# A change to a kernel

A Trainium2 kernel in Tile for eight cores. Each change is traced through the code before it is run; then its result is given, and at the end why.

## The inputs

From the reference program:

~~~python
D_MODEL = 2048
BATCH = 1
SEQ = 256
DEPTH = 1
ATTN_WIDTH = D_MODEL // 2
ATTN_HEAD_DIM = 128
N_ATTN_HEADS = ATTN_WIDTH // ATTN_HEAD_DIM
SSM_WIDTH = D_MODEL - ATTN_WIDTH
SSM_HEAD_DIM = 64
N_SSM_HEADS = SSM_WIDTH // SSM_HEAD_DIM
N_SSM_GROUPS = 2
SSM_HEADS_PER_GROUP = N_SSM_HEADS // N_SSM_GROUPS
D_STATE = 128
SSM_CONV = 4
SSM_CHUNK = 256
SSM_CONV_CH = SSM_WIDTH + 2 * N_SSM_GROUPS * D_STATE
MOBA_BLOCK = 256
MOBA_TOPK = 3
MOBA_Q_CHUNK = 32
REL_BUCKETS = 32
REL_MAX_DIST = 128
FFN_DIM = 5632
FFN_CONV = 3
IN_COLS = 3 * ATTN_WIDTH + 2 * SSM_WIDTH + 2 * N_SSM_GROUPS * D_STATE + N_SSM_HEADS
EPS = 1e-6
kernel_name = 'hymba_moba_ssd_convffn_adaln'
_drawn_inputs = setup_float32
def setup_float32(seed: int = 0) -> dict:
    key = jax.random.key(0)
    ks = jax.random.split(key, 24)
    f32 = jnp.float32
    nrm = lambda k, shape, sc: jax.random.normal(k, shape, f32) * sc
    dt0 = jnp.exp(jax.random.uniform(ks[10], (DEPTH, N_SSM_HEADS), f32)
                  * (math.log(0.1) - math.log(0.001)) + math.log(0.001))
    return {
        'x': nrm(ks[0], (BATCH, SEQ, D_MODEL), 1.0),
        'c': nrm(ks[1], (BATCH, D_MODEL), 1.0),
        'w_ada': nrm(ks[2], (DEPTH, D_MODEL, 6 * D_MODEL), 0.5 * D_MODEL ** -0.5),
        'b_ada': nrm(ks[3], (DEPTH, 6 * D_MODEL), 0.01),
        'norm_mix_g': 1.0 + nrm(ks[4], (DEPTH, D_MODEL), 0.05),
        'w_in': nrm(ks[5], (DEPTH, D_MODEL, IN_COLS), D_MODEL ** -0.5),
        'rel_bias': nrm(ks[6], (REL_BUCKETS, N_ATTN_HEADS), 0.2),
        'attn_norm_g': 1.0 + nrm(ks[7], (DEPTH, ATTN_WIDTH), 0.05),
        'conv_ssm_w': nrm(ks[8], (DEPTH, SSM_CONV, SSM_CONV_CH), SSM_CONV ** -0.5),
        'conv_ssm_b': nrm(ks[9], (DEPTH, SSM_CONV_CH), 0.01),
        'dt_bias': dt0 + jnp.log(-jnp.expm1(-dt0)),
        'a_log': jnp.log(jax.random.uniform(ks[11], (DEPTH, N_SSM_HEADS), f32, 1.0, 16.0)),
        'd_skip': 1.0 + nrm(ks[12], (DEPTH, N_SSM_HEADS), 0.1),
        'ssm_norm_g': 1.0 + nrm(ks[13], (DEPTH, SSM_WIDTH), 0.05),
        'w_out': nrm(ks[14], (DEPTH, ATTN_WIDTH + SSM_WIDTH, D_MODEL), (ATTN_WIDTH + SSM_WIDTH) ** -0.5),
        'norm_ffn_g': 1.0 + nrm(ks[15], (DEPTH, D_MODEL), 0.05),
        'w_up': nrm(ks[16], (DEPTH, D_MODEL, 2 * FFN_DIM), D_MODEL ** -0.5),
        'conv_ffn_w': nrm(ks[17], (DEPTH, FFN_CONV, 2 * FFN_DIM), FFN_CONV ** -0.5),
        'conv_ffn_b': nrm(ks[18], (DEPTH, 2 * FFN_DIM), 0.01),
        'w_down': nrm(ks[19], (DEPTH, FFN_DIM, D_MODEL), FFN_DIM ** -0.5),
        'final_norm_g': 1.0 + nrm(ks[20], (D_MODEL,), 0.05),
    }
def setup_float32(seed=0):
    import zlib
    import numpy as np
    out = dict(_drawn_inputs(seed))
    spreads = {}
    factors = {'b_ada': 3.818,
     'norm_mix_g': 3.261,
     'rel_bias': 2.914,
     'attn_norm_g': 5.412,
     'conv_ssm_b': 21.467,
     'd_skip': 111.785,
     'ssm_norm_g': 4.974,
     'norm_ffn_g': 3.674,
     'conv_ffn_b': 8.0}
    for name, (base, spread) in spreads.items():
        noise = np.random.default_rng([zlib.crc32(name.encode()), seed]).standard_normal(out[name].shape)
        drawn = base * np.exp(spread * noise) if base else spread * noise
        out[name] = __import__('jax').numpy.asarray(drawn.astype(out[name].dtype))
    for name, factor in factors.items():
        out[name] = (out[name] * factor).astype(out[name].dtype)
    return out
def setup_inputs():
    return {k: jnp.asarray(v).astype(jnp.bfloat16) for k, v in setup_float32(0).items()}
~~~

## The kernel

This version passes the check below. Parts that the changes do not touch are left out, as marked.

~~~python
import math
import ml_dtypes
import numpy as np
import concourse.bass as bass
from concourse import mybir
BF = mybir.dt.bfloat16
F32 = mybir.dt.float32
AF = mybir.ActivationFunctionType
OP = mybir.AluOpType
AX = mybir.AxisListType
ET = mybir.EngineType
NEG = -1.0e30
EPS = 1e-6
D = 2048
S = 256
KT = 16
FF = 5632
FS = 704
GROUPS = [list(range(8))]
def input_shard_spec():
    c8 = ("core_a", "core_b", "hbm")
    c4 = ("core_b", "hbm")
# ... lines 23 to 37 left out
    ident = np.eye(128, dtype=np.float32)
    flip = np.ascontiguousarray(ident[::-1])
    ones = np.ones((128, 128), np.float32)
    upper = (i[:, None] <= i[None, :]).astype(np.float32)
    big = np.concatenate([ident, flip, upper, ones, upper], axis=1)
    hot = np.zeros((33, 384), np.float32)
# ... lines 44 to 62 left out
def kernel(tc, ins, outs):
# ... lines 64 to 68 left out
    u_d = nc.dram_tensor("u_scratch", [2, 384], BF)
    x, c = ins["x"], ins["c"]
    w_ada, w_in, w_up = ins["w_ada"], ins["w_in"], ins["w_up"]
    w_out, w_down = ins["w_out"], ins["w_down"]
    pid = nc.partition_id()
    sync_dep = mybir.DependencyInfo(mybir.DependencyClass.Sync, mybir.DependencyReason.DATA)
# ... lines 75 to 78 left out
    ):
        cnt = [0]
        def T(shape, dt=BF, name=None, tag=None, **kw):
            cnt[0] += 1
            nm = name or f"t{cnt[0]}"
            return sb.tile(shape, dt, name=nm, tag=tag or nm, **kw)
        def PS(dt=F32, name=None):
            cnt[0] += 1
            return psp.tile([128, 512 if dt == F32 else 1024], dt, name=name or f"p{cnt[0]}", tag="bank")
        dn = [accp.tile([128, 512], F32, name=f"dn{i}") for i in range(2)]
        def busy(n):
            for _ in range(n):
                nc.tensor.matmul(dn[1][:, 0:512], ident, big[:, 0:512], start=True, stop=True)
        weights = []
        def wload(out, in_, eng=None, depth=3):
            i = (eng or nc.sync).dma_start(out=out, in_=in_)
            if depth and len(weights) >= depth:
                tc.add_manual_dep(i.ins, weights[-depth].ins.name, sync_dep, reason="pace")
            weights.append(i)
            return i
# ... lines 99 to 102 left out
        ident = big[:, 0:128]
        flip = big[:, 128:256]
        upper = big[:, 256:384]
        ones = big[:, 384:512]
# ... lines 107 to 109 left out
        ada = {}
        def load_ada(kind, depth):
            t = T([128, KT, 256], name=f"ada{kind}", tag="ada", bufs=3)
            for h in range(4):
                wload(t[:, 4 * h : 4 * h + 4, :], ada_src[:, 4 * h : 4 * h + 4, kind, bass.ds(pid * 256, 256)], depth=depth)
            ada[kind] = t
        x_sb = T([128, 2, D], name="x_sb", tag="x0")
# ... lines 117 to 126 left out
        nc.scalar.dma_start(out=rows1[14:16, :], in_=ins["norm_ffn_g"][0].rearrange("(i p) -> i p", p=128))
        a = pid // 4
        j4 = pid % 4
        g2 = j4 // 2
        w_in_t = w_in[0].rearrange("(k p) c -> p k c", p=128)
        win = T([128, KT, 768], name="win", tag="A")
        wdt = T([128, KT, 4], name="wdt")
        off = [
            pid * 256 + a * 2048,
            pid * 256 + a * 2048 + 1024,
            nc.s_assert_within((1 - a) * (j4 * 256) + a * (g2 * 128 + 3072) + 2048, 2048, 5248, skip_runtime_bounds_check_because="pid is in range(8)"),
            nc.s_assert_within((1 - a) * (j4 * 256) + a * (g2 * 128 + 3200) + 2176, 2176, 5504, skip_runtime_bounds_check_because="pid is in range(8)"),
        ]
        wid = [256, 256, 128, 128]
        pos = [0, 256, 512, 640]
        nc.gpsimd.dma_start(out=wdt[:], in_=w_in_t[:, :, bass.ds(j4 * 4 + 5632, 4)])
        for s_ in (0, 2, 3, 1):
            nh = wid[s_] // 64
            for h in range(nh):
                kk = KT // nh
                wload(
                    win[:, kk * h : kk * h + kk, pos[s_] : pos[s_] + wid[s_]],
                    w_in_t[:, kk * h : kk * h + kk, bass.ds(off[s_], wid[s_])],
                )
        hot = T([33, 384], name="hot")
        rel = T([33, 2], name="rel")
        nc.gpsimd.memset(rel[:], 1.0)
        nc.gpsimd.dma_start(out=hot[:], in_=hot_d[:, :])
        nc.gpsimd.dma_start(out=rel[0:32, :], in_=ins["rel_bias"][:, :])
        rows2 = T([24, 128], name="rows2")
        cw = ins["conv_ssm_w"][0]
        cb = ins["conv_ssm_b"]
        nc.gpsimd.dma_start(out=rows2[0:8, :], in_=cw[:, bass.ds(j4 * 256, 256)].rearrange("t (i p) -> t i p", p=128))
        nc.gpsimd.dma_start(out=rows2[8:12, :], in_=cw[:, bass.ds(g2 * 128 + 1024, 128)])
        nc.gpsimd.dma_start(out=rows2[12:16, :], in_=cw[:, bass.ds(g2 * 128 + 1280, 128)])
        nc.gpsimd.dma_start(out=rows2[16:18, :], in_=cb[0:1, bass.ds(j4 * 256, 256)].rearrange("o (i p) -> (o i) p", p=128))
        nc.gpsimd.dma_start(out=rows2[18:19, :], in_=cb[0:1, bass.ds(g2 * 128 + 1024, 128)])
        nc.gpsimd.dma_start(out=rows2[19:20, :], in_=cb[0:1, bass.ds(g2 * 128 + 1280, 128)])
        nc.gpsimd.dma_start(out=rows2[20:22, :], in_=ins["attn_norm_g"][0].rearrange("(i p) -> i p", p=128))
        nc.gpsimd.dma_start(out=rows2[22:24, :], in_=ins["ssm_norm_g"][0].rearrange("(i p) -> i p", p=128))
        hv = T([128, 3, 4], name="hv")
        for i, nm in enumerate(("dt_bias", "a_log", "d_skip")):
            nc.gpsimd.dma_start(out=hv[:, i, :], in_=bass.AP(ins[nm], 0, [[0, 128], [1, 4]]))
        xo = T([128, 2, 256], name="xo")
        nc.gpsimd.dma_start(out=xo[:], in_=x[0].rearrange("(i p) d -> p i d", p=128)[:, :, bass.ds(pid * 256, 256)])
        def columns(rows, n, name, dt=F32):
            p = PS(BF)
            nc.tensor.transpose(p[:, 0:n], rows[0:n, :], ident[0:n, 0:n])
            t = T([128, n], dt, name=name)
            nc.vector.tensor_copy(t[:], p[:, 0:n])
            return t
        def mod_dots(kind):
            p = PS()
            for i in range(2):
                for k in range(KT):
                    nc.tensor.matmul(p[:, i : i + 1], ada[kind][:, k, 128 * i : 128 * i + 128], sc[:, k : k + 1], start=(k == 0), stop=(k == KT - 1))
            return p
        def mod_vec(kind):
            p = mod_dots(kind)
            t = T([128, 2], F32, name=f"mod{kind}")
            nc.vector.tensor_tensor(t[:], p[:, 0:2], v1[:, 2 * kind : 2 * kind + 2], op=OP.add)
            return t
        def gather(dst, src, pattern):
            with tc.collective(replica_groups=GROUPS, shared_outs=[dst], sems=1) as cc:
                (recv,) = cc.sems
                inc = cc.remote_dma_broadcast_einops(dst, src, remote_sem=recv, repeat=pattern)
                cc.wait_inc(recv, inc, acquire=[dst])
        def gathers(*triples):
            with tc.collective(replica_groups=GROUPS, shared_outs=[t[0] for t in triples], sems=len(triples)) as cc:
                incs = [cc.remote_dma_broadcast_einops(d, s_, remote_sem=cc.sems[n], repeat=p_) for n, (d, s_, p_) in enumerate(triples)]
                for n, inc in enumerate(incs):
                    cc.wait_inc(cc.sems[n], inc, acquire=[triples[n][0]])
        sc = T([128, 16], name="sc")
        ce = T([128, 16], F32, name="ce")
        gs = T([128, 2, 2], F32, name="gs")
        gsa = T([128, 8, 2, 2], F32, name="gsa")
        junk = T([128, D], name="junk", tag="wo")
        junk2 = T([128, D], name="junk2", tag="ev3")
        ss = T([128, 2], F32, name="ss")
        rs = T([128, 2], F32, name="rs")
        eps_t = T([128, 1], F32, name="eps_t")
        xT = T([128, KT, S], name="xT", tag="H", bufs=2)
        hT = T([128, KT, S], name="hT", tag="H", bufs=2)
        scr = T([128, 8 * 2 * 258], name="scr", tag="E2")
        dg = scr[:, 0:2048].rearrange("p (i c) -> p i c", i=16)
        u_sb = T([2, 384], name="u_sb")
        bias_r = T([128, 2, 256], name="bias_r")
        xoT = T([128, 2, S], name="xoT")
        pad = T([128, 4, 4 + S], name="pad")
        identf = T([128, 128], F32, name="identf")
        with tc.manual_schedule(engines={ET.PE, ET.Activation, ET.DVE, ET.Pool}):
            nc.vector.memset(eps_t[:], EPS)
            nc.gpsimd.memset(pad[:], 0.0)
            nc.gpsimd.tensor_copy(identf[:], ident)
            nc.scalar.preload_act_table_set("natural_log_exp_and_others")
            pc = PS(BF)
            nc.tensor.transpose(pc[:, 0:16], c_sb[:], ident[0:16, 0:16])
            nc.scalar.activation(ce[:], pc[:, 0:16], AF.Exp, scale=-1.0)
            nc.vector.tensor_scalar(ce[:], ce[:], 1.0, None, op0=OP.add)
            nc.vector.reciprocal(ce[:], ce[:])
            nc.vector.tensor_tensor(sc[:], ce[:], pc[:, 0:16], op=OP.mult)
            busy(12)
            nc.scalar.activation(junk[:], x_sb[:, 0, :], AF.Square, accum_out=ss[:, 0:1])
            nc.vector.scalar_tensor_tensor(junk2[:], x_sb[:, 1, :], 1.0, x_sb[:, 1, :], op0=OP.mult, op1=OP.mult, accum_out=ss[:, 1:2])
            nc.scalar.activation(rs[:], ss[:], AF.Ln, bias=eps_t[:], scale=1.0 / D)
            nc.scalar.activation(rs[:], rs[:], AF.Exp, scale=-0.5)
            for i in range(2):
                nc.vector.tensor_scalar(x_sb[:, i, :], x_sb[:, i, :], rs[:, i : i + 1], None, op0=OP.mult)
            v1 = columns(rows1, 16, "v1")
            v2 = columns(rows2, 24, "v2")
            pu = PS()
            nc.tensor.matmul(pu[0:2, 0:384], rel[:], hot[:], start=True, stop=True)
            m1 = mod_vec(1)
            nc.vector.scalar_tensor_tensor(gs[:, 0, :], m1[:], 1.0, v1[:, 12:14], op0=OP.add, op1=OP.mult)
            nc.vector.tensor_copy(u_sb[:], pu[0:2, 0:384])
            def turn_x(q):
                p = PS(BF)
                for kk in range(4):
                    for i in range(2):
                        k = 4 * q + kk
                        nc.tensor.transpose(p[:, 256 * kk + 128 * i : 256 * kk + 128 * i + 128], x_sb[:, i, 128 * k : 128 * k + 128], ident)
                dst = xT[:, 4 * q : 4 * q + 4, :].rearrange("p k t -> p (k t)")
                if q % 2:
                    nc.vector.tensor_copy(dst, p[:])
                else:
                    nc.scalar.copy(dst, p[:])
            for q in range(4):
                turn_x(q)
            p0 = mod_dots(0)
            nc.vector.tensor_tensor(gs[:, 1, :], p0[:, 0:2], v1[:, 0:2], op=OP.add)
            nc.gpsimd.dma_start(out=u_d[:, :], in_=u_sb[:])
            gather(gsa[:], gs[:], "R p a b -> S p R a b")
            pxo = PS(BF)
            for dt_ in range(2):
                for i in range(2):
                    nc.tensor.transpose(pxo[:, 256 * dt_ + 128 * i : 256 * dt_ + 128 * i + 128], xo[:, i, 128 * dt_ : 128 * dt_ + 128], ident)
            nc.vector.tensor_copy(xoT[:].rearrange("p a t -> p (a t)"), pxo[:, 0:512])
            busy(6)
            for k in range(KT):
                s1 = gsa[:, k // 2, 0, k % 2 : k % 2 + 1]
                s2 = gsa[:, k // 2, 1, k % 2 : k % 2 + 1]
                if k % 3 == 2:
                    nc.scalar.activation(hT[:, k, :], xT[:, k, :], AF.Identity, bias=s2, scale=s1)
                else:
                    nc.vector.tensor_scalar(hT[:, k, :], xT[:, k, :], s1, s2, op0=OP.mult, op1=OP.add)
            for i in range(8):
                nc.gpsimd.tensor_scalar(dg[:, i, :], ident, v2[:, i : i + 1], None, op0=OP.mult)
# ... lines 274 to 281 left out
            for g in range(2):
                nc.gpsimd.dma_start(out=rows3[15 * g : 15 * g + 15, :], in_=fw[:, g, bass.ds(pid * FS, 640)].rearrange("t (i p) -> t i p", p=128))
                nc.gpsimd.dma_start(out=rows3[33 + 5 * g : 38 + 5 * g, :], in_=fb[0, g : g + 1, bass.ds(pid * FS, 640)].rearrange("o (i p) -> (o i) p", p=128))
            nc.gpsimd.dma_start(out=rows3[30:33, :].rearrange("t (g c) -> t g c", g=2), in_=fw[:, :, bass.ds(pid * FS + 640, 64)])
            nc.gpsimd.dma_start(out=rows3[43:44, :].rearrange("t (g c) -> t g c", g=2), in_=fb[:, :, bass.ds(pid * FS + 640, 64)])
            fin_g = T([128, 256], name="fin_g")
            nc.gpsimd.dma_start(out=fin_g[:], in_=bass.AP(ins["final_norm_g"], 0, [[0, 128], [1, 256]]))
        load_ada(2, 3)
        wo = T([128, KT, 256], name="wo", tag="wo")
        for h in range(4):
            wload(wo[:, 4 * h : 4 * h + 4, :], w_out[0].rearrange("(k p) c -> p k c", p=128)[:, 4 * h : 4 * h + 4, :])
        load_ada(4, 3)
        load_ada(3, 3)
        wu = T([128, KT, 2, FS], name="wu")
        wu_src = w_up[0].rearrange("(k p) (g c) -> p k g c", p=128, c=FF)
        def load_up(c0, c1):
            for g in range(2):
                for kq in range(4):
                    wload(wu[:, 4 * kq : 4 * kq + 4, g, c0:c1], wu_src[:, 4 * kq : 4 * kq + 4, g, bass.ds(pid * FS + c0, c1 - c0)])
        load_up(0, 256)
        pay1 = [T([128, S], name=f"pay1_{h}") for h in range(2)]
        st1 = T([1, 2, S], name="st1")
        def proj(p, c0, w=128, o0=0):
            for k in range(KT):
                nc.tensor.matmul(p[:, o0 : o0 + S], win[:, k, c0 : c0 + w], hT[:, k, :], start=(k == 0), stop=(k == KT - 1))
        def hilo(dst, p):
            nc.scalar.copy(dst[:, 0, :], p)
            nc.vector.tensor_tensor(dst[:, 1, :], p, dst[:, 0, :], op=OP.subtract)
        def attn_arm():
            qk = T([128, 4, S], name="qk")
            v_sb = T([128, 2, 256], name="v_sb")
            sq = T([128, 2, S], name="sqa")
            mx = T([128, 4], F32, name="mx")
            sm = T([128, 4], F32, name="sm")
            prs = [T([128, 384], name=f"pr{h}") for h in range(2)]
            pTs = [T([128, 384], name=f"pT{h}") for h in range(2)]
            spans = ((0, 256), (256, 384))
            def qk_proj(m):
                p = PS()
                proj(p, 128 * m)
                if m < 2:
                    nc.scalar.activation(qk[:, m, :], p[:, 0:S], AF.Identity, scale=128.0**-0.5)
                else:
                    nc.vector.tensor_copy(qk[:, m, :], p[:, 0:S])
            def logits(h):
                ps_ = PS()
                nc.tensor.matmul(ps_[:, 0:256], flip, bias_r[:, h, :], start=True, stop=False)
                nc.tensor.matmul(ps_[:, 0:256], qk[:, h, 128:256], qk[:, 2 + h, :], start=False, stop=True)
                nc.tensor.matmul(ps_[:, 256:384], flip, bias_r[:, h, 128:256], start=True, stop=False)
                nc.tensor.matmul(ps_[:, 256:384], qk[:, h, 0:128], qk[:, 2 + h, 0:128], start=False, stop=True)
                for i, (lo, hi) in enumerate(spans):
                    n = 2 * h + i
                    nc.vector.tensor_reduce(mx[:, n : n + 1], ps_[:, lo:hi], axis=AX.X, op=OP.max, negate=True)
                    nc.scalar.activation(prs[h][:, lo:hi], ps_[:, lo:hi], AF.Exp, bias=mx[:, n : n + 1], accum_out=sm[:, n : n + 1])
            def norm(h):
                nc.vector.reciprocal(sm[:, 2 * h : 2 * h + 2], sm[:, 2 * h : 2 * h + 2])
                for i, (lo, hi) in enumerate(spans):
                    nc.vector.tensor_scalar(prs[h][:, lo:hi], prs[h][:, lo:hi], sm[:, 2 * h + i : 2 * h + i + 1], None, op0=OP.mult)
            def vproj(i):
                p = PS()
                for k in range(KT):
                    nc.tensor.matmul(p[:, 0:256], hT[:, k, 128 * i : 128 * i + 128], win[:, k, 512:768], start=(k == 0), stop=(k == KT - 1))
                nc.scalar.copy(v_sb[:, i, :], p[:, 0:256])
            def turn(h):
                pt = PS(BF)
                nc.tensor.transpose(pt[:, 0:128], prs[h][:, 256:384], ident)
                nc.tensor.transpose(pt[:, 128:256], prs[h][:, 0:128], ident)
                nc.tensor.transpose(pt[:, 256:384], prs[h][:, 128:256], ident)
                nc.vector.tensor_copy(pTs[h][:], pt[:, 0:384])
            def pv(h):
                po = PS()
                nc.tensor.matmul(po[:, 0:256], v_sb[:, 0, 128 * h : 128 * h + 128], pTs[h][:, 0:256], start=True, stop=False)
                nc.tensor.matmul(po[:, 128:256], v_sb[:, 1, 128 * h : 128 * h + 128], pTs[h][:, 256:384], start=False, stop=True)
                nc.scalar.activation(sq[:, h, :], po[:, 0:256], AF.Square)
                nc.vector.tensor_scalar(pay1[h][:], po[:, 0:256], v2[:, 20 + h : 21 + h], None, op0=OP.mult)
                nc.tensor.matmul(pstat[0:1, 0:256], ones[:, 0:1], sq[:, h, :], start=(h == 0), stop=(h == 1))
            qk_proj(0)
            qk_proj(1)
            vproj(0)
            vproj(1)
            qk_proj(2)
            logits(0)
            qk_proj(3)
            logits(1)
            norm(0)
            pstat = PS()
            turn(0)
            norm(1)
            pv(0)
            turn(1)
            pv(1)
            hilo(st1, pstat[0:1, 0:256])
            busy(20)
        def ssm_arm():
            pd = PS()
            for i in range(2):
                for k in range(KT):
                    nc.tensor.matmul(pd[:, 4 * i : 4 * i + 4], hT[:, k, 128 * i : 128 * i + 128], wdt[:, k, :], start=(k == 0), stop=(k == KT - 1))
            dsk = T([128, 2], F32, name="dsk")
            ea = T([128, 4], F32, name="ea")
            nc.scalar.activation(ea[:], hv[:, 1, :], AF.Exp)
            vd = T([128, 2, 4], F32, name="vd")
            va = T([128, 2, 4], F32, name="va")
# ... lines 385 to 388 left out
            xbc = T([128, 4, S], name="xbc")
            def conv_in(m, c0):
                p = PS()
                proj(p, c0)
                nc.vector.tensor_copy(pad[:, m, 4 : 4 + S], p[:, 0:S])
            def conv(m):
                p2 = PS()
                for t in range(4):
                    nc.tensor.matmul(p2[:, 0:S], dg[:, (2 * t + m if m < 2 else 4 * m + t), :], pad[:, m, 1 + t : 1 + t + S], start=(t == 0), stop=(t == 3))
                nc.scalar.activation(xbc[:, m, :], p2[:, 0:S], AF.Silu, bias=v2[:, 16 + m : 17 + m])
# ... lines 399 to 425 left out
            for h in range(4):
# ... lines 427 to 433 left out
                L = T([128, 384], name=f"L{h}")
# ... lines 435 to 442 left out
            X = T([128, 2, 4, 64], name="X")
# ... lines 444 to 446 left out
            def zproj(m):
                p = PS()
                proj(p, 256 + 128 * m)
                nc.scalar.activation(zs[:, m, :], p[:, 0:S], AF.Silu)
            def tokens(m):
                px = PS(BF)
                for i in range(2):
                    nc.tensor.transpose(px[:, 128 * i : 128 * i + 128], xbc[:, m, 128 * i : 128 * i + 128], ident)
                nc.vector.tensor_tensor(
                    X[:, :, 2 * m : 2 * m + 2, :], px[:, 0:256].rearrange("p (i h d) -> p i h d", i=2, h=2),
                    dtv[:, :, 2 * m : 2 * m + 2].unsqueeze(3).to_broadcast([128, 2, 2, 64]), op=OP.mult,
                )
            def mix(m):
                py = PS()
                for hh in range(2):
                    h = 2 * m + hh
                    o = py[64 * hh : 64 * hh + 64, :]
                    nc.tensor.matmul(o[:, 0:256], X[:, 0, h, :], Lt[h][:, 0:256], start=True, stop=False)
                    nc.tensor.matmul(o[:, 128:256], X[:, 1, h, :], Lt[h][:, 256:384], start=False, stop=True)
                nc.vector.scalar_tensor_tensor(ys[m][:], xbc[:, m, :], dsk[:, m : m + 1], py[:, 0:256], op0=OP.mult, op1=OP.add)
            def finish(m):
                nc.vector.tensor_tensor(ys[m][:], ys[m][:], zs[:, m, :], op=OP.mult)
                nc.scalar.activation(sq[:, m, :], ys[m][:], AF.Square)
                nc.vector.tensor_scalar(pay1[m][:], ys[m][:], v2[:, 22 + m : 23 + m], None, op0=OP.mult)
            def stat(m):
                nc.tensor.matmul(pstat[0:1, 0:256], ones[:, 0:1], sq[:, m, :], start=(m == 0), stop=(m == 1))
# ... lines 473 to 476 left out
            pg = PS()
            nc.tensor.matmul(pg[:, 0:256], xbc[:, 2, 0:128], xbc[:, 3, :], start=True, stop=True)
            nc.tensor.matmul(pg[:, 256:384], xbc[:, 2, 128:256], xbc[:, 3, 128:256], start=True, stop=True)
            G = T([128, 384], name="G")
            nc.vector.tensor_tensor(G[:], pg[:, 0:384], gmask, op=OP.mult)
            for h in range(4):
                nc.vector.tensor_tensor(Lt[h][:], Lt[h][:], G[:], op=OP.mult)
            zproj(1)
            mix(0)
            mix(1)
            finish(0)
            finish(1)
            stat(0)
            stat(1)
            hilo(st1, pstat[0:1, 0:256])
            nc.scalar.preload_act_table_set("natural_log_exp_and_others")
        with tc.manual_schedule(engines={ET.PE, ET.Activation, ET.DVE}):
            for arm in tc.Switch({e: a for e in (ET.PE, ET.Activation, ET.DVE)}, 2):
                if arm == 0:
                    attn_arm()
                else:
                    ssm_arm()
        ev1 = [T([128, 8, S], name=f"ev1_{h}", tag=f"x{h}") for h in range(2)]
        sv1 = T([8, 2, S], name="sv1")
        gathers(
            (ev1[0][:], pay1[0][:], "R p t -> S p R t"),
            (ev1[1][:], pay1[1][:], "R p t -> S p R t"),
            (sv1[:], st1[:], "R p a t -> S (R p) a t"),
        )
        mid = tc.manual_schedule(engines={ET.PE, ET.Activation, ET.DVE})
        mid.__enter__()
        gate_m = mod_vec(2)
        load_ada(5, 3)
        load_up(256, 512)
        load_up(512, 704)
        wd = T([128, 8, 6, 256], name="wd", tag="A")
        wd_src = w_down[0].rearrange("(r f) c -> r f c", r=8)
        for r in range(8):
            wload(wd[:, r, 0:5, :], wd_src[r, 0:640, :].rearrange("(i p) c -> p i c", p=128))
        wload(wd[0:64, :, 5, :], wd_src[:, 640:704, :].rearrange("r p c -> p r c"))
        scale_f = mod_vec(4)
        shift_f = mod_vec(3)
        gsf = T([128, 2], F32, name="gsf")
        nc.vector.scalar_tensor_tensor(gsf[:], scale_f[:], 1.0, v1[:, 14:16], op0=OP.add, op1=OP.mult)
        R1 = T([128, 3, S], F32, name="R1")
        def sum_stat(p, n, sv):
            for q_ in range(2):
                nc.tensor.matmul(p, sel[:, 128 * n : 128 * n + 128], sv[:, q_, :], start=(q_ == 0), stop=(q_ == 1))
        def rstd(dst, p):
            nc.scalar.activation(dst, p, AF.Ln, bias=eps_t[:])
            nc.scalar.activation(dst, dst, AF.Exp, scale=-0.5)
        x1 = T([128, 2, S], F32, name="x1")
        pay2 = [T([128, 258], name=f"pay2_{i}") for i in range(2)]
        st2 = T([1, 2, S], name="st2")
        sq2 = T([128, 2, S], name="sq2")
        for i in range(2):
            nc.vector.tensor_copy(pay2[i][:, 256:258], shift_f[:, i : i + 1].to_broadcast([128, 2]))
        v3 = columns(rows3, 44, "v3")
        def tap(t, idx):
            j = 15 * (idx // 5) + 5 * t + idx % 5 if idx < 10 else 30 + t
            return v3[:, j : j + 1]
        wsum = T([128, 11], F32, name="wsum")
        for g0, st_ in ((0, 0), (5, 15)):
            nc.vector.tensor_tensor(wsum[:, g0 : g0 + 5], v3[:, st_ : st_ + 5], v3[:, st_ + 5 : st_ + 10], op=OP.add)
            nc.vector.tensor_tensor(wsum[:, g0 : g0 + 5], wsum[:, g0 : g0 + 5], v3[:, st_ + 10 : st_ + 15], op=OP.add)
        nc.vector.tensor_tensor(wsum[:, 10:11], v3[:, 30:31], v3[:, 31:32], op=OP.add)
        nc.vector.tensor_tensor(wsum[:, 10:11], wsum[:, 10:11], v3[:, 32:33], op=OP.add)
        busy(4)
        for i in range(2):
            acc = T([128, S], F32, name=f"mixacc{i}", tag="mixacc")
            tmp = T([128, S], F32, name=f"mixtmp{i}", tag="mixtmp")
            for n, (r0, r1) in enumerate(((4, 6), (6, 8), (0, 4))):
                pp = PS()
                ks = [(r, h) for h in range(2) for r in range(r0, r1)]
                for q_, (r, h) in enumerate(ks):
                    nc.tensor.matmul(pp[:, 0:S], wo[:, 2 * r + h, 128 * i : 128 * i + 128], ev1[h][:, r, :], start=(q_ == 0), stop=(q_ == len(ks) - 1))
                if i == 0 and n == 0:
                    pr1 = PS()
                    sum_stat(pr1[:, 0:256], 1, sv1)
                    sum_stat(pr1[:, 256:512], 2, sv1)
                    rstd(R1[:, 0:2, :].rearrange("p n t -> p (n t)"), pr1[:, 0:512])
                    pr0 = PS()
                    sum_stat(pr0[:, 0:256], 0, sv1)
                    rstd(R1[:, 2, :], pr0[:, 0:256])
                nc.vector.scalar_tensor_tensor(tmp[:], pp[:, 0:S], gate_m[:, i : i + 1], R1[:, n, :], op0=OP.mult, op1=OP.mult)
                nc.vector.tensor_tensor((x1[:, i, :] if n == 2 else acc[:]), tmp[:], (xoT[:, i, :] if n == 0 else acc[:]), op=OP.add)
            nc.vector.tensor_scalar(pay2[i][:, 0:S], x1[:, i, :], gsf[:, i : i + 1], None, op0=OP.mult)
            nc.scalar.activation(sq2[:, i, :], x1[:, i, :], AF.Square)
        gate_f = mod_vec(5)
        pst2 = PS()
        for i in range(2):
            nc.tensor.matmul(pst2[0:1, 0:S], ones[:, 0:1], sq2[:, i, :], start=(i == 0), stop=(i == 1))
        hilo(st2, pst2[0:1, 0:S])
        gfb = T([128, 256], F32, name="gfb", tag="zs")
        pgf = PS()
        for i in range(2):
            gd = T([128, 128], name=f"gd{i}")
            nc.vector.tensor_scalar(gd[:], ident, gate_f[:, i : i + 1], None, op0=OP.mult)
            nc.tensor.matmul(pgf[:, 128 * i : 128 * i + 128], ones, gd[:], start=True, stop=True)
        nc.vector.tensor_copy(gfb[:], pgf[:, 0:256])
        x1t = T([128, 2, 256], F32, name="x1t", tag="xbc")
        for tt in range(2):
            px1 = PS()
            for i in range(2):
                nc.tensor.transpose(px1[:, 128 * i : 128 * i + 128], x1[:, i, 128 * tt : 128 * tt + 128], identf[:])
            nc.scalar.copy(x1t[:, tt, :], px1[:, 0:256])
        busy(5)
        ev2 = [T([128, 8, 258], name=f"ev2_{i}", tag=f"E{2 + i}") for i in range(2)]
        sv2 = T([8, 2, S], name="sv2")
        gathers(
            (ev2[0][:], pay2[0][:], "R p t -> S p R t"),
            (ev2[1][:], pay2[1][:], "R p t -> S p R t"),
            (sv2[:], st2[:], "R p a t -> S (R p) a t"),
        )
        mid.__exit__(None, None, None)
        Rf = T([128, S], F32, name="Rf")
        wm = T([128, KT, 2, 64], name="wm")
        def up_tile(n, idx):
            p = PS()
            for q_ in range(KT):
                h, r = q_ // 8, q_ % 8
                k = 2 * r + h
                if idx < 5:
                    lhs = wu[:, k, 0, 128 * idx : 128 * idx + 128]
                elif idx < 10:
                    lhs = wu[:, k, 1, 128 * (idx - 5) : 128 * (idx - 5) + 128]
                else:
                    lhs = wm[:, k, :, :].rearrange("p g c -> p (g c)")
                nc.tensor.matmul(p[:, 0:257], lhs, ev2[h][:, r, 0:257], start=(q_ == 0), stop=(q_ == KT - 1))
            if n == 0:
                prf = PS()
                sum_stat(prf[:, 0:256], 3, sv2)
                rstd(Rf[:], prf[:, 0:256])
                tc.keep_in_program_order(nc.scalar.preload_act_table(AF.Silu))
            u = T([128, 4 + S], name=f"u{n}", tag="u", bufs=4)
            nc.vector.tensor_scalar(u[:, 2:4], p[:, 256:257].to_broadcast([128, 2]), -1.0, None, op0=OP.mult)
            bia = T([128, 1], F32, name=f"bia{n}", tag="bia", bufs=4)
            nc.vector.scalar_tensor_tensor(bia[:], p[:, 256:257], wsum[:, idx : idx + 1], v3[:, 33 + idx : 34 + idx], op0=OP.mult, op1=OP.add)
            nc.vector.tensor_tensor(u[:, 4 : 4 + S], p[:, 0:S], Rf[:], op=OP.mult)
            o = T([128, S], name=f"cv{n}", tag="cv", bufs=4)
            if n < 10:
                nc.scalar.activation(o[:], u[:, 4 : 4 + S], AF.Identity, bias=bia[:], scale=tap(2, idx))
            else:
                nc.vector.tensor_scalar(o[:], u[:, 4 : 4 + S], tap(2, idx), bia[:], op0=OP.mult, op1=OP.add)
            nc.vector.scalar_tensor_tensor(o[:], u[:, 3 : 3 + S], tap(1, idx), o[:], op0=OP.mult, op1=OP.add)
            nc.vector.scalar_tensor_tensor(o[:], u[:, 2 : 2 + S], tap(0, idx), o[:], op0=OP.mult, op1=OP.add)
            return o
        evs = {}
        n_up = 0
        for j_, i in enumerate((0, 1, 2, 3, 5, 4)):
            at = T([128, S], name=f"at{i}", tag=f"L{i}" if i < 4 else None)
            sg = T([128, S], name=f"sg{i}", tag="sg", bufs=2)
            if j_ % 2 == 0:
                evp = T([128, 2, 8, S], name=f"ev3_{j_}", tag="H" if j_ < 4 else "ev3", bufs=2 if j_ < 4 else 1)
            ev = evp[:, j_ % 2]
            if j_ == 2:
                for g in range(2):
                    nc.scalar.copy(wm[:, :, g, :], wu[:, :, g, 640:704])
            if i < 5:
                og = up_tile(n_up, i)
                ov = up_tile(n_up + 1, 5 + i)
                n_up += 2
                nc.scalar.activation(sg[:], og[:], AF.Silu)
                nc.vector.tensor_tensor(at[:], sg[:], ov[:], op=OP.mult)
                np_ = 128
            else:
                om = up_tile(n_up, 10)
                n_up += 1
# ... lines 645 to 652 left out
        order = (0, 1, 2, 3, 5, 4)
        def down(tt, tiles):
            for i in tiles:
                ev, np_ = evs[i]
                for r in range(8):
                    nc.tensor.matmul(
                        dn[tt][:, 0:256], ev[0:np_, r, 128 * tt : 128 * tt + 128], wd[0:np_, r, i, :],
                        start=(i == 0 and r == 0), stop=(i == order[-1] and r == 7),
                    )
        with tc.manual_schedule(engines={ET.PE}):
# ... lines 663 to 665 left out
            down(1, order[2:])
        ot = T([128, 2, 8, 256], name="ot", tag="wo")
        for tt in range(2):
            pay4 = T([128, 256], name=f"pay4_{tt}")
            ev4 = T([128, 8, 256], name=f"ev4_{tt}", tag=f"x{tt}")
            st4 = T([128, 8], F32, name=f"st4_{tt}")
            stat4 = T([128, 1], F32, name=f"stat4_{tt}")
            jk = T([128, 256], name=f"jk{tt}")
            x2 = T([128, 256], F32, name=f"x2_{tt}", tag=f"y{tt}")
            nc.vector.tensor_tensor(x2[:], dn[tt][:, 0:256], gfb[:], op=OP.mult)
            nc.vector.tensor_tensor(x2[:], x2[:], x1t[:, tt, :], op=OP.add)
            nc.scalar.activation(jk[:], x2[:], AF.Square, accum_out=stat4[:])
            nc.vector.tensor_tensor(pay4[:], x2[:], fin_g[:], op=OP.mult)
            gathers((ev4[:], pay4[:], "R p t -> S p R t"), (st4[:], stat4[:], "R p a -> S p (R a)"))
            sf = T([128, 1], F32, name=f"sf{tt}")
            nc.vector.tensor_reduce(sf[:], st4[:], axis=AX.X, op=OP.add)
            nc.scalar.activation(sf[:], sf[:], AF.Ln, bias=eps_t[:], scale=1.0 / D)
            nc.scalar.activation(sf[:], sf[:], AF.Exp, scale=-0.5)
            o = ot[:, tt]
            nc.vector.tensor_scalar(o[:, 0:6, :], ev4[:, 0:6, :], sf[:], None, op0=OP.mult)
            nc.scalar.activation(o[:, 6:8, :], ev4[:, 6:8, :], AF.Identity, scale=sf[:])
            nc.sync.dma_start(out=outs[0][0, 128 * tt : 128 * tt + 128, :], in_=o.rearrange("p r d -> p (r d)"))
~~~

## The check

Each version is built for the chip and then run in the instruction-level simulator with its race detector on. The run must end, and the outputs must be finite and agree with the reference within bounds. A version can fail by a data race, a semaphore race, a deadlock, NaN or inf, wrong values, a read of memory that it has not written, or a refusal by the build. The simulator fills memory that was never written with NaN and refuses most reads of bytes that still belong to an earlier tile. Tile gives a tile its slot at its first write; tiles of one tag take their slots in the order in which the code first writes them, while other ready work may be reordered; a deadlock over slots is found when the kernel is built.

## Change 1, to the kernel above

~~~diff
--- before.py
+++ after.py
@@ -140,14 +140,17 @@
         wid = [256, 256, 128, 128]
         pos = [0, 256, 512, 640]
         nc.gpsimd.dma_start(out=wdt[:], in_=w_in_t[:, :, bass.ds(j4 * 4 + 5632, 4)])
-        for s_ in (0, 2, 3, 1):
-            nh = wid[s_] // 64
+        def load_win(s_, after=None):
+            nh = 4
+            kk = KT // nh
             for h in range(nh):
-                kk = KT // nh
-                wload(
+                i = wload(
                     win[:, kk * h : kk * h + kk, pos[s_] : pos[s_] + wid[s_]],
                     w_in_t[:, kk * h : kk * h + kk, bass.ds(off[s_], wid[s_])],
                 )
+                if after is not None and h == 0:
+                    tc.add_manual_dep(i.ins, after.ins.name, sync_dep, reason="leave the DMA queues to the exchange")
+        load_win(0)
         hot = T([33, 384], name="hot")
         rel = T([33, 2], name="rel")
         nc.gpsimd.memset(rel[:], 1.0)
@@ -201,7 +204,6 @@
         gs = T([128, 2, 2], F32, name="gs")
         gsa = T([128, 8, 2, 2], F32, name="gsa")
         junk = T([128, D], name="junk", tag="wo")
-        junk2 = T([128, D], name="junk2", tag="ev3")
         ss = T([128, 2], F32, name="ss")
         rs = T([128, 2], F32, name="rs")
         eps_t = T([128, 1], F32, name="eps_t")
@@ -226,19 +228,14 @@
             nc.vector.reciprocal(ce[:], ce[:])
             nc.vector.tensor_tensor(sc[:], ce[:], pc[:, 0:16], op=OP.mult)
             busy(12)
-            nc.scalar.activation(junk[:], x_sb[:, 0, :], AF.Square, accum_out=ss[:, 0:1])
-            nc.vector.scalar_tensor_tensor(junk2[:], x_sb[:, 1, :], 1.0, x_sb[:, 1, :], op0=OP.mult, op1=OP.mult, accum_out=ss[:, 1:2])
-            nc.scalar.activation(rs[:], ss[:], AF.Ln, bias=eps_t[:], scale=1.0 / D)
-            nc.scalar.activation(rs[:], rs[:], AF.Exp, scale=-0.5)
             for i in range(2):
+                nc.scalar.activation(junk[:], x_sb[:, i, :], AF.Square, accum_out=ss[:, i : i + 1])
+                nc.scalar.activation(rs[:, i : i + 1], ss[:, i : i + 1], AF.Ln, bias=eps_t[:], scale=1.0 / D)
+                nc.scalar.activation(rs[:, i : i + 1], rs[:, i : i + 1], AF.Exp, scale=-0.5)
                 nc.vector.tensor_scalar(x_sb[:, i, :], x_sb[:, i, :], rs[:, i : i + 1], None, op0=OP.mult)
             v1 = columns(rows1, 16, "v1")
-            v2 = columns(rows2, 24, "v2")
-            pu = PS()
-            nc.tensor.matmul(pu[0:2, 0:384], rel[:], hot[:], start=True, stop=True)
             m1 = mod_vec(1)
             nc.vector.scalar_tensor_tensor(gs[:, 0, :], m1[:], 1.0, v1[:, 12:14], op0=OP.add, op1=OP.mult)
-            nc.vector.tensor_copy(u_sb[:], pu[0:2, 0:384])
             def turn_x(q):
                 p = PS(BF)
                 for kk in range(4):
@@ -253,9 +250,16 @@
             for q in range(4):
                 turn_x(q)
             p0 = mod_dots(0)
-            nc.vector.tensor_tensor(gs[:, 1, :], p0[:, 0:2], v1[:, 0:2], op=OP.add)
+            gs_done = nc.vector.tensor_tensor(gs[:, 1, :], p0[:, 0:2], v1[:, 0:2], op=OP.add)
+            load_win(2, gs_done)
+            load_win(3)
+            load_win(1)
+            v2 = columns(rows2, 24, "v2")
+            pu = PS()
+            nc.tensor.matmul(pu[0:2, 0:384], rel[:], hot[:], start=True, stop=True)
+            nc.vector.tensor_copy(u_sb[:], pu[0:2, 0:384])
+            gather(gsa[:], gs[:], "R p a b -> S p R a b")
             nc.gpsimd.dma_start(out=u_d[:, :], in_=u_sb[:])
-            gather(gsa[:], gs[:], "R p a b -> S p R a b")
             pxo = PS(BF)
             for dt_ in range(2):
                 for i in range(2):
@@ -294,11 +298,12 @@
         load_ada(3, 3)
         wu = T([128, KT, 2, FS], name="wu")
         wu_src = w_up[0].rearrange("(k p) (g c) -> p k g c", p=128, c=FF)
-        def load_up(c0, c1):
+        def load_up(c0, c1, after=None, first=0):
             for g in range(2):
                 for kq in range(4):
-                    wload(wu[:, 4 * kq : 4 * kq + 4, g, c0:c1], wu_src[:, 4 * kq : 4 * kq + 4, g, bass.ds(pid * FS + c0, c1 - c0)])
-        load_up(0, 256)
+                    i = wload(wu[:, 4 * kq : 4 * kq + 4, g, c0:c1], wu_src[:, 4 * kq : 4 * kq + 4, g, bass.ds(pid * FS + c0, c1 - c0)])
+                    if after is not None and 4 * g + kq == first:
+                        tc.add_manual_dep(i.ins, after.ins.name, sync_dep, reason="leave the DMA queues to the exchange")
         pay1 = [T([128, S], name=f"pay1_{h}") for h in range(2)]
         st1 = T([1, 2, S], name="st1")
         def proj(p, c0, w=128, o0=0):
@@ -307,6 +312,9 @@
         def hilo(dst, p):
             nc.scalar.copy(dst[:, 0, :], p)
             nc.vector.tensor_tensor(dst[:, 1, :], p, dst[:, 0, :], op=OP.subtract)
+        mods = {k: T([128, 2], F32, name=f"mod{k}") for k in (2, 3, 4)}
+        def mod_add(kind, p):
+            nc.vector.tensor_tensor(mods[kind][:], p[:, 0:2], v1[:, 2 * kind : 2 * kind + 2], op=OP.add)
         def attn_arm():
             qk = T([128, 4, S], name="qk")
             v_sb = T([128, 2, 256], name="v_sb")
@@ -364,14 +372,17 @@
             qk_proj(3)
             logits(1)
             norm(0)
+            norm(1)
+            mod_add(2, mod_dots(2))
+            mod_add(4, mod_dots(4))
             pstat = PS()
             turn(0)
-            norm(1)
+            turn(1)
             pv(0)
-            turn(1)
             pv(1)
             hilo(st1, pstat[0:1, 0:256])
-            busy(20)
+            mod_add(3, mod_dots(3))
+            busy(8)
         def ssm_arm():
             pd = PS()
             for i in range(2):
@@ -486,9 +497,15 @@
             mix(1)
             finish(0)
             finish(1)
+            p2_ = mod_dots(2)
+            p4_ = mod_dots(4)
             stat(0)
             stat(1)
             hilo(st1, pstat[0:1, 0:256])
+            p3_ = mod_dots(3)
+            mod_add(2, p2_)
+            mod_add(4, p4_)
+            mod_add(3, p3_)
             nc.scalar.preload_act_table_set("natural_log_exp_and_others")
         with tc.manual_schedule(engines={ET.PE, ET.Activation, ET.DVE}):
             for arm in tc.Switch({e: a for e in (ET.PE, ET.Activation, ET.DVE)}, 2):
@@ -505,20 +522,13 @@
         )
         mid = tc.manual_schedule(engines={ET.PE, ET.Activation, ET.DVE})
         mid.__enter__()
-        gate_m = mod_vec(2)
-        load_ada(5, 3)
-        load_up(256, 512)
-        load_up(512, 704)
-        wd = T([128, 8, 6, 256], name="wd", tag="A")
-        wd_src = w_down[0].rearrange("(r f) c -> r f c", r=8)
-        for r in range(8):
-            wload(wd[:, r, 0:5, :], wd_src[r, 0:640, :].rearrange("(i p) c -> p i c", p=128))
-        wload(wd[0:64, :, 5, :], wd_src[:, 640:704, :].rearrange("r p c -> p r c"))
-        scale_f = mod_vec(4)
-        shift_f = mod_vec(3)
+        gate_m, scale_f, shift_f = mods[2], mods[4], mods[3]
         gsf = T([128, 2], F32, name="gsf")
-        nc.vector.scalar_tensor_tensor(gsf[:], scale_f[:], 1.0, v1[:, 14:16], op0=OP.add, op1=OP.mult)
-        R1 = T([128, 3, S], F32, name="R1")
+        arm_done = nc.vector.scalar_tensor_tensor(gsf[:], scale_f[:], 1.0, v1[:, 14:16], op0=OP.add, op1=OP.mult)
+        load_up(0, 256, arm_done, 2)
+        xog = T([128, 2, S], F32, name="xog")
+        for i in range(2):
+            nc.vector.tensor_scalar(xog[:, i, :], xoT[:, i, :], gsf[:, i : i + 1], None, op0=OP.mult)
         def sum_stat(p, n, sv):
             for q_ in range(2):
                 nc.tensor.matmul(p, sel[:, 128 * n : 128 * n + 128], sv[:, q_, :], start=(q_ == 0), stop=(q_ == 1))
@@ -528,7 +538,7 @@
         x1 = T([128, 2, S], F32, name="x1")
         pay2 = [T([128, 258], name=f"pay2_{i}") for i in range(2)]
         st2 = T([1, 2, S], name="st2")
-        sq2 = T([128, 2, S], name="sq2")
+        sq2 = T([128, 2, S], name="sq2", tag="sqa")
         for i in range(2):
             nc.vector.tensor_copy(pay2[i][:, 256:258], shift_f[:, i : i + 1].to_broadcast([128, 2]))
         v3 = columns(rows3, 44, "v3")
@@ -541,46 +551,66 @@
             nc.vector.tensor_tensor(wsum[:, g0 : g0 + 5], wsum[:, g0 : g0 + 5], v3[:, st_ + 10 : st_ + 15], op=OP.add)
         nc.vector.tensor_tensor(wsum[:, 10:11], v3[:, 30:31], v3[:, 31:32], op=OP.add)
         nc.vector.tensor_tensor(wsum[:, 10:11], wsum[:, 10:11], v3[:, 32:33], op=OP.add)
-        busy(4)
+        busy(6)
+        lnv = T([128, 2, S], F32, name="lnv")
+        ln0 = T([128, S], F32, name="ln0", tag="v_sb")
+        ratio = T([128, 2, S], name="ratio", tag="X")
+        R0 = T([128, S], F32, name="R0", tag="bias_r")
+        pp = [PS() for i in range(2)]
+        def out_mm(r0, r1, i, first, last):
+            ks = [(r, h) for h in range(2) for r in range(r0, r1)]
+            for q_, (r, h) in enumerate(ks):
+                nc.tensor.matmul(
+                    pp[i][:, 0:S], wo[:, 2 * r + h, 128 * i : 128 * i + 128], ev1[h][:, r, :],
+                    start=(first and q_ == 0), stop=(last and q_ == len(ks) - 1),
+                )
+        out_mm(0, 4, 0, True, False)
+        pr0 = PS()
+        sum_stat(pr0[:, 0:256], 0, sv1)
+        pr1 = PS()
+        for g in range(2):
+            sum_stat(pr1[:, 256 * g : 256 * g + 256], 1 + g, sv1)
+        nc.scalar.activation(ln0[:], pr0[:, 0:256], AF.Ln, bias=eps_t[:])
+        for g in range(2):
+            nc.scalar.activation(lnv[:, g, :], pr1[:, 256 * g : 256 * g + 256], AF.Ln, bias=eps_t[:])
+            nc.vector.tensor_tensor(lnv[:, g, :], lnv[:, g, :], ln0[:], op=OP.subtract)
+        for g in range(2):
+            nc.scalar.activation(ratio[:, g, :], lnv[:, g, :], AF.Exp, scale=-0.5)
+        nc.scalar.activation(R0[:], ln0[:], AF.Exp, scale=-0.5)
+        out_mm(0, 4, 1, True, False)
+        for g in range(2):
+            for h in range(2):
+                for r in range(4 + 2 * g, 6 + 2 * g):
+                    nc.vector.tensor_tensor(ev1[h][:, r, :], ev1[h][:, r, :], ratio[:, g, :], op=OP.mult)
+            for i in range(2):
+                out_mm(4 + 2 * g, 6 + 2 * g, i, False, g == 1)
+        tm = T([128, 2, S], F32, name="tm", tag="qk")
         for i in range(2):
-            acc = T([128, S], F32, name=f"mixacc{i}", tag="mixacc")
-            tmp = T([128, S], F32, name=f"mixtmp{i}", tag="mixtmp")
-            for n, (r0, r1) in enumerate(((4, 6), (6, 8), (0, 4))):
-                pp = PS()
-                ks = [(r, h) for h in range(2) for r in range(r0, r1)]
-                for q_, (r, h) in enumerate(ks):
-                    nc.tensor.matmul(pp[:, 0:S], wo[:, 2 * r + h, 128 * i : 128 * i + 128], ev1[h][:, r, :], start=(q_ == 0), stop=(q_ == len(ks) - 1))
-                if i == 0 and n == 0:
-                    pr1 = PS()
-                    sum_stat(pr1[:, 0:256], 1, sv1)
-                    sum_stat(pr1[:, 256:512], 2, sv1)
-                    rstd(R1[:, 0:2, :].rearrange("p n t -> p (n t)"), pr1[:, 0:512])
-                    pr0 = PS()
-                    sum_stat(pr0[:, 0:256], 0, sv1)
-                    rstd(R1[:, 2, :], pr0[:, 0:256])
-                nc.vector.scalar_tensor_tensor(tmp[:], pp[:, 0:S], gate_m[:, i : i + 1], R1[:, n, :], op0=OP.mult, op1=OP.mult)
-                nc.vector.tensor_tensor((x1[:, i, :] if n == 2 else acc[:]), tmp[:], (xoT[:, i, :] if n == 0 else acc[:]), op=OP.add)
-            nc.vector.tensor_scalar(pay2[i][:, 0:S], x1[:, i, :], gsf[:, i : i + 1], None, op0=OP.mult)
+            nc.vector.scalar_tensor_tensor(tm[:, i, :], pp[i][:, 0:S], gate_m[:, i : i + 1], R0[:], op0=OP.mult, op1=OP.mult)
+            pay2_done = nc.vector.scalar_tensor_tensor(pay2[i][:, 0:S], tm[:, i, :], gsf[:, i : i + 1], xog[:, i, :], op0=OP.mult, op1=OP.add)
+        for i in range(2):
+            nc.vector.tensor_tensor(x1[:, i, :], tm[:, i, :], xoT[:, i, :], op=OP.add)
             nc.scalar.activation(sq2[:, i, :], x1[:, i, :], AF.Square)
-        gate_f = mod_vec(5)
+        load_up(256, 512, pay2_done)
+        load_up(512, 704)
+        load_ada(5, 3)
+        wd = T([128, 8, 6, 256], name="wd", tag="A")
+        wd_src = w_down[0].rearrange("(r f) c -> f r c", r=8)
+        for i in (0, 1, 2, 3, 5, 4):
+            w_ = 128 if i < 5 else 64
+            for rh in range(2):
+                wload(wd[0:w_, 4 * rh : 4 * rh + 4, i, :], wd_src[128 * i : 128 * i + w_, 4 * rh : 4 * rh + 4, :])
         pst2 = PS()
         for i in range(2):
             nc.tensor.matmul(pst2[0:1, 0:S], ones[:, 0:1], sq2[:, i, :], start=(i == 0), stop=(i == 1))
         hilo(st2, pst2[0:1, 0:S])
-        gfb = T([128, 256], F32, name="gfb", tag="zs")
-        pgf = PS()
-        for i in range(2):
-            gd = T([128, 128], name=f"gd{i}")
-            nc.vector.tensor_scalar(gd[:], ident, gate_f[:, i : i + 1], None, op0=OP.mult)
-            nc.tensor.matmul(pgf[:, 128 * i : 128 * i + 128], ones, gd[:], start=True, stop=True)
-        nc.vector.tensor_copy(gfb[:], pgf[:, 0:256])
         x1t = T([128, 2, 256], F32, name="x1t", tag="xbc")
         for tt in range(2):
             px1 = PS()
             for i in range(2):
                 nc.tensor.transpose(px1[:, 128 * i : 128 * i + 128], x1[:, i, 128 * tt : 128 * tt + 128], identf[:])
             nc.scalar.copy(x1t[:, tt, :], px1[:, 0:256])
-        busy(5)
+        busy(6)
         ev2 = [T([128, 8, 258], name=f"ev2_{i}", tag=f"E{2 + i}") for i in range(2)]
         sv2 = T([8, 2, S], name="sv2")
         gathers(
@@ -629,9 +659,25 @@
             if j_ % 2 == 0:
                 evp = T([128, 2, 8, S], name=f"ev3_{j_}", tag="H" if j_ < 4 else "ev3", bufs=2 if j_ < 4 else 1)
             ev = evp[:, j_ % 2]
+            if j_ == 5:
+                p5 = mod_dots(5)
+                gate_f = T([128, 2], F32, name="gate_f")
+                tc.keep_in_program_order(nc.vector.tensor_tensor(gate_f[:], p5[:, 0:2], v1[:, 10:12], op=OP.add))
+                gfb = T([128, 256], F32, name="gfb", tag="zs")
+                gfb2 = T([128, 256], F32, name="gfb2", tag="sqs")
+                x1tf = T([128, 2, 256], F32, name="x1tf", tag="lnv")
+                pgf = PS()
+                for g in range(2):
+                    gd = T([128, 128], name=f"gd{g}")
+                    nc.vector.tensor_scalar(gd[:], ident, gate_f[:, g : g + 1], None, op0=OP.mult)
+                    nc.tensor.matmul(pgf[:, 128 * g : 128 * g + 128], ones, gd[:], start=True, stop=True)
+                nc.scalar.copy(gfb[:], pgf[:, 0:256])
+                nc.gpsimd.tensor_tensor(gfb2[:], gfb[:], fin_g[:], op=OP.mult)
+                for tt in range(2):
+                    nc.gpsimd.tensor_tensor(x1tf[:, tt, :], x1t[:, tt, :], fin_g[:], op=OP.mult)
             if j_ == 2:
                 for g in range(2):
-                    nc.scalar.copy(wm[:, :, g, :], wu[:, :, g, 640:704])
+                    tc.keep_in_program_order(nc.scalar.copy(wm[:, :, g, :], wu[:, :, g, 640:704]))
             if i < 5:
                 og = up_tile(n_up, i)
                 ov = up_tile(n_up + 1, 5 + i)
@@ -672,10 +718,12 @@
             stat4 = T([128, 1], F32, name=f"stat4_{tt}")
             jk = T([128, 256], name=f"jk{tt}")
             x2 = T([128, 256], F32, name=f"x2_{tt}", tag=f"y{tt}")
+            x2g = T([128, 256], F32, name=f"x2g_{tt}", tag="mixtmp")
+            nc.vector.tensor_tensor(x2g[:], dn[tt][:, 0:256], gfb2[:], op=OP.mult)
             nc.vector.tensor_tensor(x2[:], dn[tt][:, 0:256], gfb[:], op=OP.mult)
+            nc.vector.tensor_tensor(pay4[:], x2g[:], x1tf[:, tt, :], op=OP.add)
             nc.vector.tensor_tensor(x2[:], x2[:], x1t[:, tt, :], op=OP.add)
             nc.scalar.activation(jk[:], x2[:], AF.Square, accum_out=stat4[:])
-            nc.vector.tensor_tensor(pay4[:], x2[:], fin_g[:], op=OP.mult)
             gathers((ev4[:], pay4[:], "R p t -> S p R t"), (st4[:], stat4[:], "R p a -> S p (R a)"))
             sf = T([128, 1], F32, name=f"sf{tt}")
             nc.vector.tensor_reduce(sf[:], st4[:], axis=AX.X, op=OP.add)
~~~

### Trace

1. Hunks in order.
 - `load_win`: four slices per part of `win` (tag "A"); part 0 loaded at once, parts 2, 3, 1 later.
 - `junk2` (tag "ev3") removed.
 - Sum of squares: both halves on ScalarE through `junk`, with `rs` per column.
 - `v2`, `pu`, `u_sb` moved after `gs_done`; `gather` moved before the `u_d` store.
 - `load_up` gains `after` and `first`.
 - `mods` and `mod_add`: dots 2, 4, 3 moved into both arms; attn turns reordered.
 - Mid section: `xog`, `lnv`, `ln0` (tag "v_sb"), `ratio` ("X"), `R0` ("bias_r"), `tm` ("qk"), `sq2` ("sqa"); one `pp` bank per i, `ev1` scaled in place; `R1` and `mixacc` gone.
 - `wd` loads re-sliced; `load_ada(5, 3)` after `pay2_done`.
 - Gate 5 moved to `j_ == 5`; new `gfb2` ("sqs") and `x1tf` ("lnv").
 - Tail: `x2g` ("mixtmp"), `pay4` by another formula.

2. `load_win` indices. `kk` = 16 // 4 = 4, so h = 0 covers k 0:4 and h = 3 covers 12:16, for every part. Parts 0, 1, 2, 3 fill columns 0:256, 256:512, 512:640 and 640:768. All of `win` is written before `proj`, which comes later in code.

3. Can `load_win(2, gs_done)` wait on itself? `gs_done` needs `ada[1]`, `ada[0]`, `sc` and `v1`. The dictionary `ada` must hold keys 1 and 0 when `mod_dots` is traced, so those loads precede parts 2, 3, 1 in code. Pacing points only backwards (`weights[-depth]`). Part 0 needs nothing from `gs`. No cycle.

4. Statistics. For i = 0, `junk` is written, `ss[:, 0:1]` accumulates, then Ln and Exp give `rs[:, 0:1]`, and VectorE scales `x_sb[:, 0, :]`. i = 1 repeats it; `junk` is rewritten on the same engine as a tracked WAW. Both columns of `rs` are written before use. `junk` precedes `wo` in tag "wo", and its last access needs no weights from `wo`.

5. Moved `v2` and `u_sb`: who reads them before the new place? The first printed reader of `v2` is the `dg` loop, after the gather. `u_sb` is written before its DMA to `u_d`. Gather then store on Pool: the gather needs `gs` from every core, and no core's `gs` depends on `u_d`, so no loop between cores arises. The read of `u_d` into `bias_r` is in left-out lines (274 to 281, presumably); it remains behind the store in code, and Tile records the dependency.

6. Dots in the arms. Tag "ada" has three slots: kinds 1 and 0, then 2 takes the third, 4 takes one slot and 3 the other, once their dots are done in the preamble. So 2, 4 and 3 can all be resident when the arms run, and neither load waits on an arm. Kind 5 needs a slot of 2, 4 or 3, free once the arms are done.
 The two column groups in one bank: i = 0 finishes its 16 matmuls before i = 1 issues `start`. That clears bits and not data, as the Trainium skill's PSUM page says, so column 0 keeps its sum.

7. Do the banks suffice in `ssm_arm`? PSUM has eight; `dn` holds two, which leaves at most six for "bank". After `mix`, PE first writes `p2_`, `p4_`, `pstat`, `p3_`: four alive. The two `py` banks are freed by VectorE in `mix`, ahead of any `mod_add`. VectorE order: `finish`, the subtract of `hilo`, then the adds 2, 4, 3. The subtract needs only `pstat` and ScalarE's copy. Even with four or five slots, older tiles release without needing `p3_`.
 In `attn_arm`, `norm(1)` writes `prs[1]` before `turn(1)`; `pTs[1]` is ready before `pv(1)`; `pstat` is first written in `pv(0)`. `mod_add(3, ...)` follows `hilo`. Each arm writes all three `mods`, so nothing reads an unwritten one.

8. `load_up(0, 256, arm_done, 2)`: the loop condition 4 * g + kq == 2 holds at g = 0, kq = 2. `arm_done` needs `mods[4]` and `v1`, and no later load. The second wait, `pay2_done`, needs `wo` (earlier in the queue), `ev1`, `sv1` and `mods`. Neither depends on a weight behind the wait. `wu` columns 0:256, 256:512 and 512:704 all precede `up_tile` in code.

9. Reused tags, in bytes per partition: `v_sb` 2*256*2 = 1024 against `ln0` 1024; `X` 1024 against `ratio` 1024; `bias_r` 1024 against `R0` 1024; `qk` 2048 against `tm` 2048; "sqa" 1024 against 1024; `lnv` 2048 against `x1tf` 2048. Is an old tile read after the new first write? `bias_r`, `qk`, `v_sb` and `X` have printed readers only in the arms, all earlier in code on manually ordered engines. `lnv` is last read by the `ratio` Exp, far ahead of `x1tf`. Growth: `xog` and `lnv` add 4096, while `R1` 3072, `mixacc` 1024 and the own slot of `sq2` 1024 go; whether "sqs" already exists is in left-out lines, and at worst it adds 1024. The total does not grow.

10. Output product. PE order: `out_mm(0, 4, 0)` with start, `pr0`, `pr1`, `out_mm(0, 4, 1)` with start, then g = 0 for both i, then g = 1 with stop. `pp[0]` stays open while `pr0` and `pr1` are used: does a `start` there clear its bits? They are separate PS tiles of a whole 2 KiB bank each, and `pp[1]` is another, so no. Within `pr1`, the second group's start clears only bits; the first half is already complete.
 VectorE at g = 0 writes `ev1[h][:, 4:6, :]`, at g = 1 rows 6:8; PE reads those after, by tracked RAW. Rows 0:4 are untouched. The gather's `acquire` comes before both, so no remote write into `ev1` is outstanding.

11. Values. `lnv[g]` = ln v_g − ln v_0, with `ratio` = exp(−0.5 ·) = R_g/R_0; rows 4:6 take stat 1 and 6:8 stat 2, the pairing the removed loop used (n = 0 with (4, 6)). Multiplying by `R0` restores each group. The extra bf16 rounding of `ratio` and `ev1` is relative and small. `pay2` = tm·gsf + xoT·gsf = x1·gsf. `x1` is written before `sq2` and the transposes.

12. Operands. The `tm` instruction reads one PSUM tensor, `pp[i]`, plus SBUF `R0`. `gfb` reaches GpSimd from SBUF by `nc.scalar.copy`, so GpSimd touches no PSUM. All new two-input VectorE operations start at partition 0, so no quadrants differ.

13. `wd`: `f r c` slices [128, 4, 256] at f = 128·i match `wd[0:128, 4*rh:4*rh+4, i, :]`; i = 5 covers 640:704 on 64 partitions. Every (r, i) read by `down` is written. Tag "A" frees after the arms.

14. `j_ == 5`: inner loops use g and tt, leaving i = 4 intact, so `up_tile` gets the right index. `gate_f` in program order needs `ada[5]`, whose load waits only on earlier work. `gfb`, `gfb2` and `x1tf` are written before the tail. Was a bank possibly starved? `p5` and `pgf` are each released by one read, so they drain.

15. Tail: `pay4` = dn·gfb·fin_g + x1t·fin_g equals x2·fin_g. `x2g_1` waits for `pay4_0`, which waits on nothing of tt = 1.

16. Weighing: no fault followed from a printed line. The riskiest access is the in-place scaling of `ev1` between open groups in `pp`; the separate banks and `acquire=[triples[n][0]]` close it. Residual risk lies in program-order pins and left-out lines. The forecast is that the version passes.

Verdict before the run: it passes the check (chance of passing: 80 in 100).

### Result

The version passed the check.

## Why change 1 passed

A near version was refused by the build:

~~~text
ValueError: Not enough space for pool "sb" with 215.59375 kb per partition, max_allocated=0 in MemoryType.SB. There was 207.8740234375 kb per partition left
Pool allocated at kernel.py:89
~~~

From that version to this one:

~~~diff
--- before.py
+++ after.py
@@ -539,5 +539,5 @@
         pay2 = [T([128, 258], name=f"pay2_{i}") for i in range(2)]
         st2 = T([1, 2, S], name="st2")
-        sq2 = T([128, 2, S], name="sq2")
+        sq2 = T([128, 2, S], name="sq2", tag="sqa")
         for i in range(2):
             nc.vector.tensor_copy(pay2[i][:, 256:258], shift_f[:, i : i + 1].to_broadcast([128, 2]))
@@ -553,7 +553,8 @@
         nc.vector.tensor_tensor(wsum[:, 10:11], wsum[:, 10:11], v3[:, 32:33], op=OP.add)
         busy(6)
-        lnv = T([128, 3, S], F32, name="lnv")
-        ratio = T([128, 2, S], name="ratio")
-        R0 = T([128, S], F32, name="R0")
+        lnv = T([128, 2, S], F32, name="lnv")
+        ln0 = T([128, S], F32, name="ln0", tag="v_sb")
+        ratio = T([128, 2, S], name="ratio", tag="X")
+        R0 = T([128, S], F32, name="R0", tag="bias_r")
         pp = [PS() for i in range(2)]
         def out_mm(r0, r1, i, first, last):
@@ -570,11 +571,11 @@
         for g in range(2):
             sum_stat(pr1[:, 256 * g : 256 * g + 256], 1 + g, sv1)
-        nc.scalar.activation(lnv[:, 2, :], pr0[:, 0:256], AF.Ln, bias=eps_t[:])
+        nc.scalar.activation(ln0[:], pr0[:, 0:256], AF.Ln, bias=eps_t[:])
         for g in range(2):
             nc.scalar.activation(lnv[:, g, :], pr1[:, 256 * g : 256 * g + 256], AF.Ln, bias=eps_t[:])
-            nc.vector.tensor_tensor(lnv[:, g, :], lnv[:, g, :], lnv[:, 2, :], op=OP.subtract)
+            nc.vector.tensor_tensor(lnv[:, g, :], lnv[:, g, :], ln0[:], op=OP.subtract)
         for g in range(2):
             nc.scalar.activation(ratio[:, g, :], lnv[:, g, :], AF.Exp, scale=-0.5)
-        nc.scalar.activation(R0[:], lnv[:, 2, :], AF.Exp, scale=-0.5)
+        nc.scalar.activation(R0[:], ln0[:], AF.Exp, scale=-0.5)
         out_mm(0, 4, 1, True, False)
         for g in range(2):
@@ -584,5 +585,5 @@
             for i in range(2):
                 out_mm(4 + 2 * g, 6 + 2 * g, i, False, g == 1)
-        tm = T([128, 2, S], F32, name="tm")
+        tm = T([128, 2, S], F32, name="tm", tag="qk")
         for i in range(2):
             nc.vector.scalar_tensor_tensor(tm[:, i, :], pp[i][:, 0:S], gate_m[:, i : i + 1], R0[:], op0=OP.mult, op1=OP.mult)
@@ -664,6 +665,6 @@
                 tc.keep_in_program_order(nc.vector.tensor_tensor(gate_f[:], p5[:, 0:2], v1[:, 10:12], op=OP.add))
                 gfb = T([128, 256], F32, name="gfb", tag="zs")
-                gfb2 = T([128, 256], F32, name="gfb2")
-                x1tf = T([128, 2, 256], F32, name="x1tf")
+                gfb2 = T([128, 256], F32, name="gfb2", tag="sqs")
+                x1tf = T([128, 2, 256], F32, name="x1tf", tag="lnv")
                 pgf = PS()
                 for g in range(2):
~~~

It passes because tiles of the mid-section and of the block under `if j_ == 5:` borrow slots whose owners are finished. The message decides the limit: the near version's pool "sb" wanted 215.59375 KiB per partition and 207.8740234375 were left, an excess of about 7.72 KiB.

The differing lines recover the following bytes per partition: `sq2` in "sqa" 1024, `lnv` cut from three rows to two 1024, `ratio` in "X" 1024, `R0` in "bias_r" 1024, `tm` in "qk" 2048 and `x1tf` in "lnv" 2048. `ln0` costs nothing in "v_sb". That is 8192 bytes, giving 207.59375 KiB, which fits. `gfb2` in "sqs" saves another 1024 if that tag already exists (its lines are left out), giving 206.59375.

Sharing by tag is a rule of Tile, with a slot as large as the tag's largest tile. These printed old owners match their borrowers in size: `qk` 2048, `v_sb` 1024, `X` 1024, `bias_r` 1024, `sqa` 1024.

Sharing is sound because the printed readers of these owners lie in the arms, before the new first writes. `lnv` is last read by `nc.scalar.activation(ratio[:, g, :], lnv[:, g, :], AF.Exp, scale=-0.5)`, before `x1tf` is written.

The other exposed place is scaling `ev1` between open accumulations. `pp = [PS() for i in range(2)]` keeps each group in its own bank, so the `start` of `pr0` or `pr1` clears none of its bits.

The trace in hindsight. Step 9 decided the case. Its count agrees with the message: `xog` and `lnv` add 4096 while `R1`, `mixacc` and the slot of `sq2` give back 5120, and "sqs" adds at most 1024. The near version lies 8192 above the passing kernel, which puts that kernel at 207.59375 KiB and the new one no higher.

Step 10 closed the other main risk. Step 5 placed the read of `u_d` in left-out lines as a presumption. Step 6 took the loads of kinds 1 and 0 from left-out lines, and step 7 used an unprinted number of banks. The result shows that none of these, nor the slot and queue waits of steps 3, 8 and 14, made a fault in the build or the simulator; it does not show what the left-out lines hold, and no run on a chip is shown.

To carry over. When a change to a nearly full Tile pool adds tiles, total the bytes added against those removed, and for each borrowed tag check that the slot is large enough and that the old tile's last reader comes before the new first write.
